# Retiming of the attention batches, the unit-1 query and key scores, the first gate normalisations and the ScalarE table loads in the fused attention, gMLP and PEER kernel

A Trainium2 kernel in raw Bass, reviewed for correctness before it was run.

## The reference

~~~python
import math
import jax, jax.numpy as jnp
from jax import lax
import numpy as np
D_MODEL = 1024
BATCH = 1
SEQ = 512
DEPTH = 1
ATTN_HEADS = 8
ATTN_HEAD_DIM = 64
ATTN_WIDTH = ATTN_HEADS * ATTN_HEAD_DIM
GMLP_GROUPS = 8
GMLP_GROUP_DIM = 64
GMLP_WIDTH = GMLP_GROUPS * GMLP_GROUP_DIM
MIX_WIDTH = ATTN_WIDTH + GMLP_WIDTH
IN_COLS = 3 * ATTN_WIDTH + 2 * GMLP_WIDTH
Q_BLOCK = 128
GMLP_CHUNK = 128
PEER_HEADS = 8
PEER_N_KEYS = 128
PEER_N_EXPERTS = PEER_N_KEYS * PEER_N_KEYS
PEER_QUERY_DIM = 256
PEER_HALF = PEER_QUERY_DIM // 2
PEER_TOPK = 16
PEER_TOKEN_BLOCK = 128
PLE_DIM = 256
LN_EPS = 1e-5
DEEPNORM_ALPHA = (2.0 * DEPTH) ** 0.25
DEEPNORM_BETA = (8.0 * DEPTH) ** -0.25
kernel_name = "hybrid_sb_attn_gmlp_peer_deepnorm"
def layer_norm(x, g, b):
    xf = x.astype(jnp.float32)
    mu = jnp.mean(xf, axis=-1, keepdims=True)
    var = jnp.mean(jnp.square(xf - mu), axis=-1, keepdims=True)
    y = (xf - mu) * lax.rsqrt(var + LN_EPS)
    return (y * g.astype(jnp.float32) + b.astype(jnp.float32)).astype(x.dtype)
def rms_norm(x, g):
    xf = x.astype(jnp.float32)
    y = xf * lax.rsqrt(jnp.mean(jnp.square(xf), axis=-1, keepdims=True) + LN_EPS)
    return (y * g.astype(jnp.float32)).astype(x.dtype)
def stick_breaking_attention(q, k, v):
    B, S, H, dh = q.shape
    nb = S // Q_BLOCK
    qh = q.transpose(0, 2, 1, 3)
    kh = k.transpose(0, 2, 1, 3)
    vh = v.transpose(0, 2, 1, 3)
    q_blocks = qh.reshape(B, H, nb, Q_BLOCK, dh).transpose(2, 0, 1, 3, 4)
    starts = jnp.arange(nb, dtype=jnp.int32) * Q_BLOCK
    scale = 1.0 / math.sqrt(dh)
    s_idx = jnp.arange(S, dtype=jnp.int32)
    def block(args):
        qb, start = args
        z = jnp.einsum('bhtd,bhsd->bhts', qb, kh).astype(jnp.float32) * scale
        t_idx = start + jnp.arange(Q_BLOCK, dtype=jnp.int32)
        mask = s_idx[None, :] < t_idx[:, None]
        log_beta = jax.nn.log_sigmoid(z)
        log_1m_beta = jnp.where(mask, jax.nn.log_sigmoid(-z), 0.0)
        suffix = lax.cumsum(log_1m_beta, axis=3, reverse=True) - log_1m_beta
        a = jnp.where(mask, jnp.exp(log_beta + suffix), 0.0)
        return jnp.einsum('bhts,bhsd->bhtd', a.astype(vh.dtype), vh)
    out = lax.map(block, (q_blocks, starts))
    return out.transpose(1, 0, 3, 2, 4).reshape(B, S, H * dh)
def gmlp_spatial_gating(u, v, vn_g, vn_b, w_s, b_s):
    B, S, _ = v.shape
    nc = S // GMLP_CHUNK
    v = layer_norm(v, vn_g, vn_b)
    vc = v.reshape(B, nc, GMLP_CHUNK, GMLP_GROUPS, GMLP_GROUP_DIM)
    causal = jnp.tril(jnp.ones((GMLP_CHUNK, GMLP_CHUNK), dtype=w_s.dtype))
    mixed = jnp.einsum('gts,bcsgd->bctgd', w_s * causal[None], vc)
    mixed = mixed + b_s.T[None, None, :, :, None]
    return u * mixed.reshape(B, S, GMLP_WIDTH)
def peer(x, w_q, sub_keys, u_tab, v_tab):
    B, S, D = x.shape
    q = (x @ w_q).reshape(B, S, PEER_HEADS, 2, PEER_HALF)
    scores = jnp.einsum('bshpk,hpnk->bshpn', q, sub_keys).astype(jnp.float32)
    s1, i1 = lax.top_k(scores[:, :, :, 0, :], PEER_TOPK)
    s2, i2 = lax.top_k(scores[:, :, :, 1, :], PEER_TOPK)
    cand = (s1[..., :, None] + s2[..., None, :]).reshape(B, S, PEER_HEADS, PEER_TOPK * PEER_TOPK)
    top_s, top_c = lax.top_k(cand, PEER_TOPK)
    ia = top_c // PEER_TOPK
    ib = top_c % PEER_TOPK
    ids = (jnp.take_along_axis(i1, ia, axis=-1) * PEER_N_KEYS
           + jnp.take_along_axis(i2, ib, axis=-1))
    gates = jax.nn.softmax(top_s, axis=-1).astype(x.dtype)
    T = B * S
    nblk = T // PEER_TOKEN_BLOCK
    xt = x.reshape(nblk, PEER_TOKEN_BLOCK, D)
    idt = ids.reshape(nblk, PEER_TOKEN_BLOCK, PEER_HEADS, PEER_TOPK)
    gt = gates.reshape(nblk, PEER_TOKEN_BLOCK, PEER_HEADS, PEER_TOPK)
    def block(args):
        xb, idb, gb = args
        ue = jnp.take(u_tab, idb, axis=0)
        h = jnp.einsum('thkd,td->thk', ue, xb)
        act = gb * jax.nn.gelu(h, approximate=False)
        ve = jnp.take(v_tab, idb, axis=0)
        return jnp.einsum('thk,thkd->td', act, ve)
    out = lax.map(block, (xt, idt, gt))
    return out.reshape(B, S, D)
def setup_inputs(seed: int = 0) -> dict:
    key = jax.random.key(seed)
    ks = jax.random.split(key, 24)
    f32 = jnp.float32
    n = lambda k, shape, s: jax.random.normal(k, shape, f32) * s
    L = DEPTH
    return {
        "x": n(ks[0], (BATCH, SEQ, D_MODEL), 1.0),
        "p": n(ks[1], (DEPTH, BATCH, SEQ, PLE_DIM), 1.0),
        "w_in": n(ks[2], (L, D_MODEL, IN_COLS), D_MODEL ** -0.5),
        "attn_out_g": 1.0 + n(ks[3], (L, ATTN_WIDTH), 0.05),
        "gmlp_vn_g": 1.0 + n(ks[4], (L, GMLP_WIDTH), 0.05),
        "gmlp_vn_b": n(ks[5], (L, GMLP_WIDTH), 0.02),
        "gmlp_ws": n(ks[6], (L, GMLP_GROUPS, GMLP_CHUNK, GMLP_CHUNK), GMLP_CHUNK ** -0.5),
        "gmlp_bs": 1.0 + n(ks[7], (L, GMLP_GROUPS, GMLP_CHUNK), 0.1),
        "gmlp_out_g": 1.0 + n(ks[8], (L, GMLP_WIDTH), 0.05),
        "w_out": n(ks[9], (L, MIX_WIDTH, D_MODEL), MIX_WIDTH ** -0.5 * DEEPNORM_BETA),
        "ln1_g": 1.0 + n(ks[10], (L, D_MODEL), 0.05),
        "ln1_b": n(ks[11], (L, D_MODEL), 0.02),
        "peer_wq": n(ks[12], (L, D_MODEL, PEER_HEADS * PEER_QUERY_DIM), D_MODEL ** -0.5),
        "peer_subkeys": n(ks[13], (L, PEER_HEADS, 2, PEER_N_KEYS, PEER_HALF), PEER_HALF ** -0.5),
        "peer_u": n(ks[14], (L, PEER_N_EXPERTS, D_MODEL), D_MODEL ** -0.5),
        "peer_v": n(ks[15], (L, PEER_N_EXPERTS, D_MODEL), DEEPNORM_BETA),
        "ln2_g": 1.0 + n(ks[16], (L, D_MODEL), 0.05),
        "ln2_b": n(ks[17], (L, D_MODEL), 0.02),
        "ple_wproj": n(ks[18], (L, PLE_DIM, D_MODEL), PLE_DIM ** -0.5 * DEEPNORM_BETA),
        "ple_wgate": n(ks[19], (L, D_MODEL, D_MODEL), D_MODEL ** -0.5),
        "ple_bgate": n(ks[20], (L, D_MODEL), 0.02),
        "ln3_g": 1.0 + n(ks[21], (L, D_MODEL), 0.05),
        "ln3_b": n(ks[22], (L, D_MODEL), 0.02),
    }
def reference(x, p, w_in, attn_out_g, gmlp_vn_g, gmlp_vn_b, gmlp_ws, gmlp_bs, gmlp_out_g, w_out,
              ln1_g, ln1_b, peer_wq, peer_subkeys, peer_u, peer_v, ln2_g, ln2_b,
              ple_wproj, ple_wgate, ple_bgate, ln3_g, ln3_b):
    B, S, D = x.shape
    for i in range(DEPTH):
        h = x @ w_in[i]
        q, k, v, gu, gv = jnp.split(
            h, [ATTN_WIDTH, 2 * ATTN_WIDTH, 3 * ATTN_WIDTH, 3 * ATTN_WIDTH + GMLP_WIDTH], axis=-1)
        hs = (B, S, ATTN_HEADS, ATTN_HEAD_DIM)
        attn = stick_breaking_attention(q.reshape(hs), k.reshape(hs), v.reshape(hs))
        attn = rms_norm(attn, attn_out_g[i])
        gm = gmlp_spatial_gating(jax.nn.gelu(gu, approximate=False), jax.nn.gelu(gv, approximate=False),
                                 gmlp_vn_g[i], gmlp_vn_b[i], gmlp_ws[i], gmlp_bs[i])
        gm = rms_norm(gm, gmlp_out_g[i])
        mix = jnp.concatenate([attn, gm], axis=-1) @ w_out[i]
        x = layer_norm(DEEPNORM_ALPHA * x + mix, ln1_g[i], ln1_b[i])
        ffn = peer(x, peer_wq[i], peer_subkeys[i], peer_u[i], peer_v[i])
        x = layer_norm(DEEPNORM_ALPHA * x + ffn, ln2_g[i], ln2_b[i])
        gate = jax.nn.sigmoid(x @ ple_wgate[i] + ple_bgate[i])
        ple = gate * (p[i] @ ple_wproj[i])
        x = layer_norm(DEEPNORM_ALPHA * x + ple, ln3_g[i], ln3_b[i])
    return x
_drawn_inputs = setup_inputs
def setup_inputs(seed=0):
    import zlib
    import numpy as np
    out = dict(_drawn_inputs(seed))
    spreads = {}
    factors = {'gmlp_vn_b': 3.793, 'ln2_b': 2.969, 'ple_bgate': 29.207, 'ln3_b': 2.835}
    for name, (base, spread) in spreads.items():
        noise = np.random.default_rng([zlib.crc32(name.encode()), seed]).standard_normal(out[name].shape)
        drawn = base * np.exp(spread * noise) if base else spread * noise
        out[name] = __import__('jax').numpy.asarray(drawn.astype(out[name].dtype))
    for name, factor in factors.items():
        out[name] = (out[name] * factor).astype(out[name].dtype)
    return out
~~~

## The kernel before

This version passed the check below.

Parts that the change does not touch are left out, as marked.

~~~python
import math
from contextlib import ExitStack
import numpy as np
import concourse.bass as bass
from concourse import mybir
FP32 = mybir.dt.float32
U32 = mybir.dt.uint32
I32 = mybir.dt.int32
ALU = mybir.AluOpType
ACT = mybir.ActivationFunctionType
AX = mybir.AxisListType
P = 128
D = 1024
S = 512
NT = S // P
KD = D // P
AH, DH = 8, 64
AW = AH * DH
G = 8
WB = AW // P
PH, TOPK, NKEY = 8, 16, 128
QD = 256
PLE = 256
EPS = 1e-5
ALPHA = 2.0 ** 0.25
QSCALE = 1.0 / math.sqrt(DH)
NEG = -3.0e38
MASKED = -float(2 ** 30)
SEED = 1597463007.0
RING = 8
GRP = 2
NG = TOPK // GRP
HALF = D // 2
REST = S - P
UNITS = ([(0, h, 0) for h in range(PH)]
         + [(1, 7, 0), (1, 6, 0), (1, 5, 0), (1, 4, 0), (2, 4, 0), (2, 3, 0), (1, 3, 0), (1, 2, 0)]
         + [(2, 2, 0), (3, 2, 0), (3, 1, 0), (2, 1, 0), (1, 1, 0), (1, 0, 0), (2, 0, 0), (3, 0, 0)]
         + [(3, 7, 0), (2, 7, 0), (2, 6, 1), (2, 5, 0), (3, 5, 0), (3, 6, 1), (3, 4, 0), (3, 3, 1)])
NU = len(UNITS)
assert sorted((t, h) for t, h, _ in UNITS) == [(t, h) for t in range(NT) for h in range(PH)]
RUN = []
for _u in range(NU):
    RUN.append(0 if _u == 0 else RUN[-1] + (UNITS[_u][0] != UNITS[_u - 1][0]))
NR = RUN[-1] + 1
RUN_TILE = [UNITS[RUN.index(r)][0] for r in range(NR)]
RUN_END = [NU - 1 - RUN[::-1].index(r) for r in range(NR)]
TAILS = (0, 1, 2, 3)
TAIL_AT = {0: 155, 1: 179, 2: 226}
Y_STATS, GATE_1, EMBED_0, GATE_ARG, Y_RESCALE = 2, 8, 11, 12, 10
Y_VAR = {0: 3, 1: 4, 2: 3}
ADD_0, EMBED_1, ADD_1 = 18, 17, 20
LAST_VAR = {0: 26, 1: 26, 2: 22}
assert RUN_END[NR - 1 - RUN_TILE[::-1].index(1)] == 21 and RUN_END[NR - 1 - RUN_TILE[::-1].index(2)] == 27
def run_bank(r):
    return 2 if r >= 3 and r % 2 else 0
def wq_load(u):
    n, held = 0, None
    fresh = False
    for t, h, b in UNITS[:u + 1]:
        fresh = False
        if b == UNITS[u][2]:
            if h != held:
                n, held, fresh = n + 1, h, True
    return fresh, n
PIECES = (("k", 0), ("k", 1), ("q", 0), ("q", 1), ("k", 2), ("v", 1), ("k", 3), ("q", 2), ("q", 3),
          ("gu", 0), ("gu", 1), ("gu", 2), ("gu", 3), ("v", 2), ("v", 3))
HALF_AT = ((2, 3), (4, 5), (6, 7), (8, 9), (10, 11), (12, 13), (14, 15), (16, 17),
           (19, 20), (21, 22), (23, 24), (25, 27), (28, 29), (30, 32), (33, 35))
NP = len(PIECES)
LAG = 3
WOUT_PARTS = ((0, 2), (2, 4), (4, 6), (6, 7), (7, 8))
MIX_AT = {1: 4, 2: 11, 3: 12}
MIX_BANK = {0: 3, 1: 2, 2: 3, 3: 2}
KEEP_MIX_AT = {1: 7, 2: 13, 3: 14}
BATCHES = ([(0, range(8)), (1, range(4)), (1, range(4, 8))]
           + [(2, (2 * i, 2 * i + 1)) for i in range(4)] + [(3, (2 * i, 2 * i + 1)) for i in range(4)])
Z_AT = (None, 18, 26, 34, 41, 47, 53, 64, 71, 79, 86)
TO_ABS, TO_LOG, TO_SUMS, TO_EXP, TO_SQUARE, TO_KEEP = 2, 2, 4, 6, 7, 9
TILE_LAST = {0: 0, 1: 2, 2: 6, 3: 10}
OUT_AT = {1: 36, 2: 63, 3: 98}
OUT_PARTS = {
    1: dict(p1=1, p2=3, p3=6, p4=7, rms=1, a1=4, a2=5,
            s0=8, a3=9, a4=9, s1=9, mv=11, n0=13, n1=14),
    2: dict(p1=1, p2=2, p3=3, p4=10, rms=1, a1=4, a2=6,
            s0=7, a3=7, a4=14, s1=14, mv=14, n0=15, n1=19),
    3: dict(p1=2, p2=5, p3=6, p4=7, rms=5, a1=6, a2=7,
            s0=8, a3=9, a4=9, s1=11, mv=12, n0=13, n1=19),
}
SPREAD_AT, COLUMNS_AT, PICK_AT, SUMS_AT, SPREAD_SUMS_AT, SCALE_AT = 120, 130, 131, 133, 143, 147
def out_step(t, part):
    return OUT_AT[t] + OUT_PARTS[t][part]
def z_bank(m):
    return 5 if m == 0 else 2
def av_bank(m):
    return 1 if m == 0 else 4
def piece_of(t, i):
    return NP + 7 * (t - 1) + i
def piece_bank(p):
    return 5 + p % 2
class Counter:
    def __init__(self, sem):
        self.sem, self.n = sem, 0
    def inc(self, instruction, by=1):
        instruction.then_inc(self.sem, by)
        self.n += by
def build(nc, a, out):
    ctx = ExitStack()
    with ctx:
        def sb(name, shape, dt=FP32):
            return ctx.enter_context(nc.sbuf_tensor(name, shape, dt))
        def sem(name):
            return ctx.enter_context(nc.semaphore(name))
        ident = sb("ident", [P, P])
        neg_tri = sb("neg_tri", [P, P])
        neg_one = sb("neg_one", [P, P])
        neg_mask = sb("neg_mask", [P, P])
# ... lines 117 to 229 left out
        ps = ctx.enter_context(nc.psum_tensor("ps", [P, 8, 512], FP32))
# ... lines 231 to 433 left out
        def _(pool):
# ... lines 435 to 456 left out
            def gather_unit(u):
                if u:
                    pool.wait_ge(ids_ready, u + 2)
                for c in range(TOPK):
                    if u == 0 and c in (0, TOPK // 2):
                        pool.wait_ge(ids_ready, 1 + c // (TOPK // 2))
                    if u == 0 and c == 0:
                        pool.wait_ge(score_done, 1)
                    if u == 0 and c == 6:
                        pool.wait_ge(proj_done, 8)
                    if u * TOPK + c >= RING:
                        pool.wait_ge(slot_free, u * TOPK + c - RING + 1)
                    nc.gpsimd.indirect_dma_start(
                        out=rows[:, c % RING, :], out_offset=None, in_=a["uv"][:, :],
                        in_offset=bass.IndirectOffsetOnAxis(ap=ids[:, u % 4, c:c + 1], axis=0),
                    ).then_inc(rows_in[c % RING], 16)
# ... lines 473 to 475 left out
        def _(pe):
# ... lines 477 to 610 left out
            def transposes(bank, src, j):
# ... lines 612 to 614 left out
                return i
            def query(u):
                t, h, b = UNITS[u]
                pe.wait_ge(wq_in[b], 16 * wq_load(u)[1])
# ... lines 619 to 721 left out
            def piece_half(p, half):
                kind, b = PIECES[p]
                if half == 0 and p >= 2:
                    wait_taken(p - 2)
                if kind == "v":
# ... lines 727 to 768 left out
            def weight_sums(j, k0):
                if k0 == 0 and j == 0:
                    pe.wait_ge(tail_in, 16 * 3)
                    pe.wait_ge(cols_kept, 1)
# ... lines 773 to 787 left out
            def gate_product(i, c0, c1, k0, k1, bank, place=0):
                t = TAILS[i]
                if bank in (4, 5) and k0 == 0:
                    pe.wait_ge(y_read, i + 1)
                for k in range(k0, k1):
# ... lines 793 to 813 left out
            def background(step):
# ... lines 815 to 821 left out
                for m in range(1, len(BATCHES)):
                    if step == Z_AT[m] + TO_EXP:
                        weigh_values(m)
                for m in range(1, len(BATCHES)):
                    if step == Z_AT[m]:
                        open_scores(m)
                    if step == Z_AT[m] + TO_SUMS:
                        subtract_sums(m)
                for t in range(1, NT):
# ... lines 831 to 851 left out
                for i in range(NT - 1):
                    b = TAIL_AT[TAILS[i]]
                    if step == b:
                        y_transposes(i)
                    if step == b + 1 and i == 0:
                        pe.wait_ge(bias_kept, 2)
                    if step in (b + 1, b + 2):
                        gate_product(i, 0, HALF, 4 * (step - b - 1), 4 * (step - b), 6)
                    if step in (b + GATE_1, b + GATE_1 + 1):
                        k = 4 * (step - b - GATE_1)
                        gate_product(i, HALF, D, k, k + 4, 4)
                    if step == b + EMBED_0:
                        embedding_product(i, 0, 5)
                    if step == b + EMBED_1:
                        pe.wait_ge(gate_arg, 2 * i + 1)
                        embedding_product(i, 1, 6)
                if step == NU * NG - 6:
                    pe.wait_ge(run_added, NR - 1)
                    for j in range(2):
                        embedding_product(NT - 1, j, 2 - run_bank(NR - 1) + j)
            def combine(u, c):
                r = RUN[u]
                first = c == 0 and (u == 0 or RUN[u - 1] != r)
                last = c == TOPK - 1 and u == RUN_END[r]
                if first and r:
                    pe.wait_ge(run_added, r if r < 3 else r - 1)
                very_last = u * TOPK + c + 1 == NU * TOPK
                if not very_last:
                    pe.wait_ge(scaled, u * TOPK + c + 1)
                for k in range(KD):
                    if very_last and k % 4 == 0:
                        pe.wait_ge(last_scaled, k // 4 + 1)
                    i = mm(ps[:, run_bank(r) + k // 4, (k % 4) * P:(k % 4 + 1) * P],
                           rows[:, c % RING, D + k * P:D + (k + 1) * P], ident[:, :], is_transpose=True,
                           start=(first and k % 4 == 0), stop=last, skip_group_check=True)
                    if very_last and k % 4 == 3:
                        i.then_inc(last_summed, 1)
                if not very_last:
                    i.then_inc(slot_free, 1)
            for u in range(NU):
                for c in range(TOPK):
                    combine(u, c)
                    if u == 0 and c == 1:
                        query(1)
                    if u == 0 and c == 3:
                        pe.wait_ge(subk_in, 16)
                        key_scores(1)
                    if c == 10 and u + 2 < NU:
                        query(u + 2)
                    if c == 12 and u + 2 < NU:
                        key_scores(u + 2)
                    if c % 2:
                        background(u * NG + c // 2)
            last = NT - 1
            quarters = [(c * QD, (c + 1) * QD, (6, 7, run_bank(NR - 1), run_bank(NR - 1) + 1)[c]) for c in range(4)]
            pe.wait_ge(ple_used, 2 * last)
            pe.wait_ge(score_used, NU)
            for c, (c0, c1, bank) in enumerate(quarters):
                if c == 0:
                    pe.wait_ge(run_added, NR)
                gate_product(last, c0, c1, 0, KD // 2, bank)
                if c == 0:
                    y_transposes(last)
            for c, (c0, c1, bank) in enumerate(quarters):
                gate_product(last, c0, c1, KD // 2, KD, bank)
        @block.scalar
        def _(act):
            fn = nc.scalar.activation
            def sizes(m):
                e = e_0 if m == 0 else e_buf[(m - 1) % 2]
                t, heads = BATCHES[m]
                w = len(heads) // 2 * (t + 1) * P
                act.wait_ge(z_done, m + 1)
                if m >= 3:
                    act.wait_ge(av_done, m - 1)
                fn(e[:, :, 0:w], ps[:, z_bank(m):z_bank(m) + 2, 0:w], ACT.Abs).then_inc(act_at, 1)
            def log_terms(m):
                e = e_0 if m == 0 else e_buf[(m - 1) % 2]
                t, heads = BATCHES[m]
                w = len(heads) // 2 * (t + 1) * P
                act.wait_ge(act_at, 2 * m + 1)
                fn(e[:, :, 0:w], e[:, :, 0:w], ACT.Exp, scale=-1.0).then_inc(act_at, 1)
                act.wait_ge(act_at, 2 * m + 2)
                fn(e[:, :, 0:w], e[:, :, 0:w], ACT.Ln, bias=1.0).then_inc(log_ready, 1)
# ... lines 936 to 954 left out
            def scale_x(t):
                act.wait_ge(x_in[t], 16)
                fn(x1[t], x1[t], ACT.Copy, scale=ALPHA).then_inc(x_scaled, 1)
            def keep_gv(t):
                act.wait_ge(proj_done, 3 if t == 0 else 5 + t)
                fn(gv[t], ps[:, 2 if t == 0 else 1 + t, :], ACT.Gelu).then_inc(gv_kept, 1)
            def keep_query(u):
                act.wait_ge(q_done, u + 1)
                act.wait_ge(score_done, u)
# ... lines 964 to 969 left out
            def keep_x1T(t, j):
# ... lines 971 to 974 left out
                else:
                    p = piece_of(t, 5 + j)
                    act.wait_ge(piece_done, p + 1)
                    fn(dst, blocks(piece_bank(p)), ACT.Copy).then_inc(piece_taken[p % 2], 1)
            act.preload_act_table_set("natural_log_exp_and_others")
            act.wait_ge(proj_done, 2)
            fn(q_tok0, ps[:, 1, :], ACT.Copy, scale=QSCALE).then_inc(q0_tok, 1)
            act.wait_ge(q0_tr, 1)
            fn(q_0, blocks(4), ACT.Copy).then_inc(q0_kept, 1)
            sizes(0)
            log_terms(0)
            keep_gv(0)
            act.preload_act_table_set("natural_log_exp_and_others")
            exp_args(0)
            act.wait_ge(cols0_tr, 1)
            fn(cols0[:, :], ps[:, 0, 0:2 * KD + G], ACT.Copy).then_inc(cols0_kept, 1)
            act.wait_ge(av_done, 1)
            fn(squares_0, ps[:, av_bank(0), :], ACT.Square, accum_out=ssq0[:, 0:1]).then_inc(attn_sq, 1)
            scale_x(0)
            act.wait_ge(proj_done, 5)
            fn(gu_0, ps[:, 0, :], ACT.Gelu).then_inc(gu0_kept, 1)
            act.wait_ge(gm_ready, 1)
            act.wait_ge(attn_sq, 1)
            fn(squares_0, gu_0, ACT.Square, accum_out=ssq0[:, 1:2]).then_inc(gm_sq, 1)
            for k in range(KD):
                act.wait_ge(pre_tr, k // 4 + 1)
                fn(pre_T[:, k, 0:P], ps[:, (4, 7)[k // 4], k % 4 * P:(k % 4 + 1) * P], ACT.Copy,
                   scale=ln1_cols[:, k:k + 1]).then_inc(pre_kept, 1)
            for half in range(2):
                act.wait_ge(q_done if half else query0_done, 1)
                fn(pre_q[:, half, :], ps[:, 5 + half, 0:P + 2], ACT.Copy).then_inc(pre_q_kept, 1)
                if half == 0:
                    act.wait_ge(pre_rows_done, 1)
                    fn(pre_rows[:, 0:NKEY], ps[0:2, 2, 0:NKEY], ACT.Copy).then_inc(pre_rows_kept, 1)
            act.wait_ge(fix0_tr, 1)
            fn(fix0T, ps[0:2, 4, 0:P], ACT.Copy).then_inc(fix0_kept, 1)
            act.wait_ge(pre_rows_done, 2)
            fn(pre_rows[:, NKEY:2 * NKEY], ps[0:2, 2, NKEY:2 * NKEY], ACT.Copy).then_inc(pre_rows_kept, 1)
            keep_gv(1)
            keep_gv(2)
            act.preload_act_table_set("natural_log_exp_and_others")
            gate_exp(0)
            keep_gv(3)
            keep_x1T(0, 0)
            keep_x1T(0, 1)
            def keep_piece(p):
                kind, b = PIECES[p]
                act.wait_ge(piece_done, p + 1)
                src = ps[:, piece_bank(p), 0:REST].rearrange("p (t n) -> p t n", t=3)
                if kind == "q":
                    fn(q_rest[:, :, b, :], src, ACT.Copy, scale=QSCALE).then_inc(piece_taken[p % 2], 1)
                else:
                    fn(gu_rest[:, :, b, :], src, ACT.Gelu).then_inc(piece_taken[p % 2], 1)
            def keep_gain(i):
                act.wait_ge(gain_spread, i + 1)
                fn(gains[i], pair(4), ACT.Copy, scale=-1.0).then_inc(gain_kept, 1)
            def keep_sums():
                act.wait_ge(sums_done, 2)
                fn(sum_rows, pair(4)[0:2, :], ACT.Copy).then_inc(sums_kept, 1)
            def keep_bias(j):
                act.wait_ge(bias_spread, j + 1)
                fn(gate_bias[:, j * HALF:(j + 1) * HALF], ps[:, 6, :], ACT.Copy).then_inc(bias_kept, 1)
            def keep_columns():
                act.wait_ge(cols_done, 1)
                fn(gcols[:, :, :], ps[:, 6, 0:2 * KD].rearrange("p (i k) -> p k i", i=2), ACT.Copy).then_inc(cols_kept, 1)
            def gate_sigmoid(i, n, c0, c1):
                act.wait_ge(gate_arg, 2 * i + n + 1)
                fn(gate[:, c0:c1], gate[:, c0:c1], ACT.Sigmoid).then_inc(gate_ready, 1)
            def activate(u, g):
                i = u % 4
                ends = u == NU - 1 and g == NG - 1
                cols = slice(g * GRP, (g + 1) * GRP - ends)
                act.wait_ge(dots_done, u * TOPK + cols.stop)
                if g == 0:
                    act.wait_ge(gates_ready, u + 1)
                fn(gel[:, i, cols], hid[:, i, cols], ACT.Gelu).then_inc(gel_ready, 1)
                act.wait_ge(gel_ready, u * NG + g + 1)
                for c in range(cols.start, cols.stop):
                    fn(actv[:, i, c:c + 1], gel[:, i, c:c + 1], ACT.Copy, scale=gates[:, i, c:c + 1])\
                        .then_inc(actv_ready, 1)
                for c in range(cols.start, cols.stop):
                    act.wait_ge(actv_ready, u * TOPK + c + 1)
# ... lines 1057 to 1062 left out
            def background(step):
                for p in range(NP):
                    if PIECES[p][0] in ("q", "gu") and step == HALF_AT[p][1] + LAG:
                        keep_piece(p)
                for m in range(1, len(BATCHES)):
                    if step == Z_AT[m] + TO_SQUARE:
                        square_attn(m)
                for t in range(1, NT):
                    if step == OUT_AT[t] - 2:
                        square_gm(t)
                    if step == OUT_AT[t] + 2:
                        scale_x(t)
                    for j in range(2):
                        if step == out_step(t, f"n{j}") + 2:
                            keep_x1T(t, j)
                for m in range(1, len(BATCHES)):
                    if step == Z_AT[m] + TO_ABS:
                        sizes(m)
                for i in range(len(gains)):
                    if step == SPREAD_AT + 2 + 2 * i:
                        keep_gain(i)
                if step == COLUMNS_AT + 2:
                    keep_columns()
                if step == SUMS_AT + KD + 1:
                    keep_sums()
                for j in range(2):
                    if step == SPREAD_SUMS_AT + 3 + 4 * j:
                        keep_bias(j)
                for i in range(NT - 1):
                    b = TAIL_AT[TAILS[i]]
                    if step == b + GATE_ARG + 1:
                        gate_sigmoid(i, 0, 0, HALF)
                        gate_sigmoid(i, 1, HALF, D)
                logs = [m for m in range(1, len(BATCHES)) if step == Z_AT[m] + TO_LOG]
                exps = [m for m in range(1, len(BATCHES)) if step == Z_AT[m] + TO_EXP]
                ranked = step % NG == (5 if step >= NG else 7) and step // NG + 1 < NU
                if logs or exps or ranked:
                    act.preload_act_table_set("natural_log_exp_and_others")
                if ranked:
                    gate_exp(step // NG + 1)
                for m in exps:
                    exp_args(m)
                for m in logs:
                    log_terms(m)
            for u in range(NU):
                for g in range(NG):
                    activate(u, g)
                    if u == 0 and g == 1:
                        keep_query(1)
                    if g == 6 and u + 2 < NU:
                        keep_query(u + 2)
                    background(u * NG + g)
            for c in range(4):
                gate_sigmoid(NT - 1, c, c * QD, (c + 1) * QD)
        @block.vector
        def _(dve):
            v = nc.vector
            seen = Counter(dve_at)
            def step(ins):
                seen.inc(ins)
                dve.wait_ge(dve_at, seen.n)
            def rsqrt(n, out_):
                var, y, w = var_e[:, 0:n], rinv[:, 0:n], rtmp[:, 0:n]
                if n == 1:
                    minus_half = rtmp[:, 1:2]
                    v.tensor_scalar(minus_half, var, -0.5, None, ALU.mult)
                step(v.tensor_scalar(rbits[:, 0:n], var.bitcast(I32), 1, None, ALU.arith_shift_right))
                step(v.tensor_scalar(y.bitcast(I32), rbits[:, 0:n], -1.0, SEED, ALU.mult, ALU.add))
                for i in range(3):
                    if n == 1:
                        step(v.scalar_tensor_tensor(out=w, in0=y, scalar=minus_half, in1=y, op0=ALU.mult,
                                                    op1=ALU.mult))
                    else:
                        step(v.tensor_tensor(w, y, y, ALU.mult))
                        step(v.scalar_tensor_tensor(out=w, in0=w, scalar=-0.5, in1=var, op0=ALU.mult, op1=ALU.mult))
                    step(v.scalar_tensor_tensor(out=out_ if i == 2 else y, in0=w, scalar=1.5, in1=y,
                                                op0=ALU.add, op1=ALU.mult))
            def half_stats(src, j):
                step(v.bn_stats(stats[:, j, :], src))
            def mean_var(n=2):
                step(v.bn_aggr(aggr[:, :], stats[:, 0:n, :]))
                step(v.tensor_scalar_add(var_e[:, 0:1], aggr[:, 1:2], EPS))
                rsqrt(1, rstd[:, 0:1])
            def centre(dst, src, g):
                step(v.scalar_tensor_tensor(out=dst, in0=src, scalar=aggr[:, 0:1], in1=g,
                                            op0=ALU.subtract, op1=ALU.mult))
            def rescale_half(src, b, j, done):
                cols = slice(j * HALF, (j + 1) * HALF)
# ... lines 1151 to 1224 left out
            def rank_rest(u):
# ... lines 1226 to 1228 left out
                step(v.max_index(out=besti[:, 8:16], in_max=best[:, i, 8:16], in_values=cleft))
                v.tensor_scalar(negmax[:, i:i + 1], best[:, i, 0:1], -1.0, None, ALU.mult)
                v.tensor_scalar(nib[:, 0, :], besti[:, :], 4, None, ALU.logical_shift_right)
                step(v.tensor_scalar(nib[:, 1, :], besti[:, :], 15, None, ALU.bitwise_and))
                step(v.tensor_copy(nibf[:, :, :], nib[:, :, :]))
            def rank_ids(u):
# ... lines 1235 to 1243 left out
            def rank_first():
# ... lines 1245 to 1250 left out
                for part in range(2):
# ... lines 1252 to 1254 left out
                    step(v.max_index(out=besti[:, r], in_max=best[:, 0, r], in_values=src))
                    v.tensor_scalar(nib[:, 0, r], besti[:, r], 4, None, ALU.logical_shift_right)
                    step(v.tensor_scalar(nib[:, 1, r], besti[:, r], 15, None, ALU.bitwise_and))
                    step(v.tensor_copy(nibf[:, :, r], nib[:, :, r]))
                    want = nibf[:, :, r].unsqueeze(3).to_broadcast([P, 2, n, TOPK])
# ... lines 1260 to 1264 left out
                    if part:
                        step(v.tensor_scalar(best[:, 0, :], best[:, 0, :], rstd[:, 0:1], None, ALU.mult))
                        step(v.tensor_scalar(negmax[:, 0:1], best[:, 0, 0:1], -1.0, None, ALU.mult))
                    v.scalar_tensor_tensor(out=ids[:, 0, r], in0=pick[:, 0, r], scalar=float(NKEY),
                                           in1=pick[:, 1, r], op0=ALU.mult, op1=ALU.add).then_inc(ids_ready, 1)
                    if part == 0:
                        step(v.match_replace(out=cleft, in_to_replace=best[:, 0, r], in_values=cand, imm_value=NEG))
            def norm_gates(u):
                i = u % 4
                dve.wait_ge(exp_ready, u + 1)
                step(v.reciprocal(erec[:, i:i + 1], esum[:, i:i + 1]))
                v.tensor_scalar(gates[:, i, :], expv[:, i, :], erec[:, i:i + 1], None, ALU.mult)\
                    .then_inc(gates_ready, 1)
            dve.wait_ge(proj_done, 1)
# ... lines 1279 to 1285 left out
            dve.wait_ge(proj_done, 4)
            v.tensor_copy(v_tok[:, 0, :], ps[:, 7, :]).then_inc(v0_kept, 1)
            dve.wait_ge(attn_sq, 1)
            rms_0(0)
            v.tensor_scalar(attn_tok0, ps[:, av_bank(0), :], rsn[:, 0:1], None, ALU.mult).then_inc(attn0_scaled, 1)
            dve.wait_ge(cols0_kept, 1)
            v.tensor_copy(pre_T[:, :, P:P + 2], ln1_cols.rearrange("p (i k) -> p k i", i=2)).then_inc(pre_cols_ready, 1)
            dve.wait_ge(mixed_done, 1)
            bias = bs_0.unsqueeze(2).to_broadcast([P, G, DH])
            step(v.tensor_tensor(mixed_0.rearrange("p (g n) -> p g n", g=G),
                                 ps[:, MIX_BANK[0], :].rearrange("p (g n) -> p g n", g=G), bias, ALU.add))
            dve.wait_ge(gain_cols_in, 32)
            dve.wait_ge(attn0_tr, 1)
            v.tensor_tensor(attnT[0], blocks(4), gA[:, :].unsqueeze(2).to_broadcast([P, WB, P]), ALU.mult)\
                .then_inc(attn_kept, 1)
            dve.wait_ge(gu0_kept, 1)
            v.tensor_tensor(gu_0, mixed_0, gu_0, ALU.mult).then_inc(gm_ready, 1)
            dve.wait_ge(gm_sq, 1)
            rms_0(1)
            v.tensor_scalar(gu_0, gu_0, rsn[:, 1:2], None, ALU.mult).then_inc(gm0_scaled, 1)
            dve.wait_ge(gm0_tr, 1)
            v.tensor_tensor(gmT[0], blocks(7), gG[:, :].unsqueeze(2).to_broadcast([P, WB, P]), ALU.mult)\
                .then_inc(gm_kept, 1)
            dve.wait_ge(x_scaled, 1)
            for j in range(2):
                half = x1[0][:, j * HALF:(j + 1) * HALF]
                dve.wait_ge(out0_done, j + 1)
                v.tensor_tensor(half, ps[:, 5 + j, :], half, ALU.add).then_inc(pre_ready, 1)
            for j in range(2):
                dve.wait_ge(pre_ready, j + 1)
                half_stats(x1[0][:, j * HALF:(j + 1) * HALF], j)
            mean_var()
            v.tensor_scalar(fix0[:, 0:1], aggr[:, 0:1], -1.0, None, ALU.mult)
            v.tensor_tensor(fix0[:, 1:2], var_e[:, 0:1], rstd[:, 0:1], ALU.mult).then_inc(fix0_ready, 1)
            rank_keys(0, 0)
            rank_keys(0, 1)
            rank_first()
            dve.wait_ge(ln1_in, 32)
            normed_halves(x1[0], ln1_g, ln1_b, x1_ready)
            norm_gates(0)
            def dots(u, g):
                i, t = u % 4, UNITS[u][0]
                for c in range(g * GRP, (g + 1) * GRP):
                    r = rows[:, c % RING, 0:D]
                    dve.wait_ge(rows_in[c % RING], u * (16 * TOPK // RING) + 16 * (c // RING + 1))
                    v.tensor_tensor_reduce(out=r, in0=r, in1=x1[t], scale=1.0, scalar=0.0,
                                           op0=ALU.mult, op1=ALU.add,
                                           accum_out=hid[:, i, c:c + 1]).then_inc(dots_done, 1)
            def keep_piece(p):
                kind, b = PIECES[p]
                dve.wait_ge(piece_done, p + 1)
                if kind == "k":
                    v.tensor_copy(kT[:, b, P:S], ps[:, piece_bank(p), 0:REST]).then_inc(piece_taken[p % 2], 1)
                else:
                    v.tensor_copy(v_tok[:, b, :], ps[:, piece_bank(p), :]).then_inc(piece_taken[p % 2], 1)
            def keep_mix(t):
                if t == 1:
                    dve.wait_ge(bs_in, 32)
                dve.wait_ge(mixed_done, t + 1)
                v.tensor_tensor(gv[t].rearrange("p (b n) -> p b n", b=WB), blocks(MIX_BANK[t]), bs_b, ALU.add)\
                    .then_inc(mixed_kept, 1)
            def make_gm(t):
                if t == 1:
                    for p in (11, 12):
                        dve.wait_ge(piece_taken[p % 2], p // 2 + 1)
                    dve.wait_ge(mixed_kept, NT - 1)
                v.tensor_tensor(gmT[t], gv[t].rearrange("p (b n) -> p b n", b=WB), gmT[t], ALU.mult)\
                    .then_inc(gm_ready, 1)
            def add_piece(t, i):
                p = piece_of(t, i)
                j = (i - 1) // 2
                half = x1[t][:, j * HALF:(j + 1) * HALF]
                dve.wait_ge(piece_done, p + 1)
                if i == 1:
                    dve.wait_ge(x_scaled, t + 1)
                if i in (2, 4):
                    dve.wait_ge(piece_taken[(p - 1) % 2], (p - 1) // 2 + 1)
                n = 2 * t + i % 2
                v.scalar_tensor_tensor(out=half, in0=ps[:, piece_bank(p), :], scalar=rsn[:, n:n + 1], in1=half,
# ... lines 1365 to 1418 left out
            def background(at_step):
                for p in range(NP):
                    if PIECES[p][0] in ("k", "v") and at_step == HALF_AT[p][1] + LAG:
                        keep_piece(p)
                if at_step == 0:
# ... lines 1424 to 1434 left out
                for m in range(1, len(BATCHES)):
                    if at_step == Z_AT[m] + TO_SUMS:
                        soft_part(m)
                    if at_step == Z_AT[m] + TO_KEEP:
                        keep_attn(m)
                for t in range(1, NT):
# ... lines 1441 to 1447 left out
                    for i in range(1, 5):
                        if at_step == out_step(t, f"a{i}"):
                            add_piece(t, i)
                        if i in (2, 4) and at_step == out_step(t, f"s{i // 2 - 1}"):
                            p = piece_of(t, i)
                            dve.wait_ge(piece_taken[p % 2], p // 2 + 1)
                            half_stats(x1[t][:, (i // 2 - 1) * HALF:i // 2 * HALF], i // 2 - 1)
                    if at_step == out_step(t, "mv"):
                        mean_var()
                    for j in range(2):
                        if at_step == out_step(t, f"n{j}"):
                            normed_half(x1[t], ln1_g, ln1_b, j, x1_ready)
                if at_step == PICK_AT:
                    pick_rows()
                for k in range(KD):
                    if at_step == SCALE_AT + k:
                        scale_gate(k)
                for i in range(NT - 1):
                    b = TAIL_AT[TAILS[i]]
                    if at_step == b + Y_STATS:
                        y_stats(i)
                    if at_step == b + Y_VAR[TAILS[i]]:
                        mean_var()
                    if at_step == b + Y_VAR[TAILS[i]] + 1:
                        y_centre(i)
                    if at_step == b + Y_RESCALE:
                        y_rescale(i)
                    if at_step == b + GATE_ARG:
                        gate_args(i, 0, 0, HALF, 6)
                        gate_args(i, 1, HALF, D, 4)
                    if at_step == b + ADD_0:
                        add_embedding(i, 0, 0, HALF, 5, 0, 0)
                    if at_step == b + ADD_1:
                        add_embedding(i, 1, HALF, D, 6, 0, 1)
                    b += LAST_VAR[TAILS[i]]
                    if at_step == b:
                        mean_var()
                    if at_step in (b + 1, b + 2):
                        normed_half(x2[TAILS[i]], ln3_g, ln3_b, at_step - b - 1, out_ready)
            for u in range(NU):
                for g in range(NG):
                    dots(u, g)
                    if u and RUN[u] != RUN[u - 1] and g == (0 if RUN[u] < 3 else 1 if RUN_END[RUN[u - 1]] in (21, 27) else 5):
                        add_run(RUN[u - 1])
                    if u + 1 < NU:
                        first = 0 if u else 2
                        if g in (first, first + 1):
                            rank_keys(u + 1, g - first)
                        if g == first + 2:
                            rank_sums(u + 1)
                        if g == first + 3:
                            rank_rest(u + 1)
                        if g == first + 4:
                            rank_ids(u + 1)
                    if u == 1 and g == 0:
                        norm_gates(1)
                    if 0 < u < NU - 1 and g == 6:
                        norm_gates(u + 1)
                    background(u * NG + g)
            last = NT - 1
            free = 2 - run_bank(NR - 1)
            c, i = TOPK - 1, (NU - 1) % 4
            dve.wait_ge(gel_ready, NU * NG + 1)
            for j in range(2):
                r = rows[:, c % RING, D + j * HALF:D + (j + 1) * HALF]
                v.tensor_scalar(r, r, gel[:, i, c:c + 1], gates[:, i, c:c + 1], ALU.mult, ALU.mult)\
                    .then_inc(last_scaled, 1)
            add_run(NR - 1)
            y_stats(last)
            mean_var()
            y_centre(last)
            y_rescale(last)
            for c in range(5):
                if c < 4:
                    gate_args(last, c, c * QD, (c + 1) * QD, (6, 7, run_bank(NR - 1), run_bank(NR - 1) + 1)[c])
                if c:
                    add_embedding(last, c - 1, (c - 1) * QD, c * QD, free + (c - 1) // 2, (c - 1) % 2 * QD, c - 1)
            mean_var(4)
            normed_halves(x2[TAILS[last]], ln3_g, ln3_b, out_ready)
def kernel(**inputs):
    import concourse.bacc as _bacc
    from concourse.bass_utils import run_bass_kernel_spmd as _run
    f = {k: np.asarray(x) for k, x in inputs.items()}
    def chunks(w):
        return w.reshape(-1, P, w.shape[-1]).transpose(1, 0, 2)
    def blocks(w):
        return w.reshape(KD, P, WB, P).transpose(1, 2, 0, 3).reshape(P, -1)
    w = f["w_in"][0]
    x = f["x"][0]
    arrays = {
        "xT": chunks(x.T),
        "x": x.reshape(NT, P, D).transpose(1, 0, 2),
        "w_q": blocks(w[:, 0:AW]),
        "w_k": blocks(w[:, AW:2 * AW]),
        "w_v": chunks(w[:, 2 * AW:3 * AW]).reshape(P, -1),
# ... lines 1543 to 1560 left out
    for name, array in arrays.items():
        data[f"in_{name}"] = np.ascontiguousarray(array)
        aps[name] = nc.dram_tensor(f"in_{name}", array.shape, FP32, kind="ExternalInput").ap()
    out = nc.dram_tensor("out_0", (1, S, D), FP32, kind="ExternalOutput").ap()
# ... lines 1565 to 1567 left out
~~~

## The change

The change shortens the start of the expert phase and reduces activation-table switching on ScalarE. The query and key scores of unit 1 are issued earlier on TensorE and kept earlier on ScalarE, and the gate normalisation of unit 0 moves behind the first dot products. The first four background attention batches start one step later, so that for three of them the log terms share a step with a gate exponential. The Gelu table set is preloaded after each exp/ln burst in ScalarE's `background`, so the load falls in a gap instead of in front of the next Gelu.

~~~diff
--- before.py
+++ after.py
@@ -73,9 +73,9 @@
 MIX_BANK = {0: 3, 1: 2, 2: 3, 3: 2}
 KEEP_MIX_AT = {1: 7, 2: 13, 3: 14}
 BATCHES = ([(0, range(8)), (1, range(4)), (1, range(4, 8))]
            + [(2, (2 * i, 2 * i + 1)) for i in range(4)] + [(3, (2 * i, 2 * i + 1)) for i in range(4)])
-Z_AT = (None, 18, 26, 34, 41, 47, 53, 64, 71, 79, 86)
+Z_AT = (None, 19, 27, 35, 42, 47, 53, 64, 71, 79, 86)
 TO_ABS, TO_LOG, TO_SUMS, TO_EXP, TO_SQUARE, TO_KEEP = 2, 2, 4, 6, 7, 9
 TILE_LAST = {0: 0, 1: 2, 2: 6, 3: 10}
 OUT_AT = {1: 36, 2: 63, 3: 98}
 OUT_PARTS = {
@@ -889,12 +889,12 @@
                 if not very_last:
                     i.then_inc(slot_free, 1)
             for u in range(NU):
                 for c in range(TOPK):
+                    if u == 0 and c == 0:
+                        query(1)
                     combine(u, c)
                     if u == 0 and c == 1:
-                        query(1)
-                    if u == 0 and c == 3:
                         pe.wait_ge(subk_in, 16)
                         key_scores(1)
                     if c == 10 and u + 2 < NU:
                         query(u + 2)
@@ -1010,11 +1010,11 @@
             fn(fix0T, ps[0:2, 4, 0:P], ACT.Copy).then_inc(fix0_kept, 1)
             act.wait_ge(pre_rows_done, 2)
             fn(pre_rows[:, NKEY:2 * NKEY], ps[0:2, 2, NKEY:2 * NKEY], ACT.Copy).then_inc(pre_rows_kept, 1)
             keep_gv(1)
-            keep_gv(2)
             act.preload_act_table_set("natural_log_exp_and_others")
             gate_exp(0)
+            keep_gv(2)
             keep_gv(3)
             keep_x1T(0, 0)
             keep_x1T(0, 1)
             def keep_piece(p):
@@ -1103,13 +1103,15 @@
                 for m in exps:
                     exp_args(m)
                 for m in logs:
                     log_terms(m)
+                if logs or exps or ranked:
+                    act.preload_act_table_set("gelu_and_others")
             for u in range(NU):
                 for g in range(NG):
+                    if u == 0 and g == 0:
+                        keep_query(1)
                     activate(u, g)
-                    if u == 0 and g == 1:
-                        keep_query(1)
                     if g == 6 and u + 2 < NU:
                         keep_query(u + 2)
                     background(u * NG + g)
             for c in range(4):
@@ -1321,9 +1323,8 @@
             rank_keys(0, 1)
             rank_first()
             dve.wait_ge(ln1_in, 32)
             normed_halves(x1[0], ln1_g, ln1_b, x1_ready)
-            norm_gates(0)
             def dots(u, g):
                 i, t = u % 4, UNITS[u][0]
                 for c in range(g * GRP, (g + 1) * GRP):
                     r = rows[:, c % RING, 0:D]
@@ -1485,9 +1486,13 @@
                     if at_step in (b + 1, b + 2):
                         normed_half(x2[TAILS[i]], ln3_g, ln3_b, at_step - b - 1, out_ready)
             for u in range(NU):
                 for g in range(NG):
+                    if u == 1 and g == 0:
+                        norm_gates(1)
                     dots(u, g)
+                    if u == 0 and g == 0:
+                        norm_gates(0)
                     if u and RUN[u] != RUN[u - 1] and g == (0 if RUN[u] < 3 else 1 if RUN_END[RUN[u - 1]] in (21, 27) else 5):
                         add_run(RUN[u - 1])
                     if u + 1 < NU:
                         first = 0 if u else 2
@@ -1498,10 +1503,8 @@
                         if g == first + 3:
                             rank_rest(u + 1)
                         if g == first + 4:
                             rank_ids(u + 1)
-                    if u == 1 and g == 0:
-                        norm_gates(1)
                     if 0 < u < NU - 1 and g == 6:
                         norm_gates(u + 1)
                     background(u * NG + g)
             last = NT - 1
~~~

## The check

The check is the build for the chip, then a run in the instruction-level simulator with its race detector on. The run must end, and the outputs must be finite and agree with the reference within bounds. The ways it can end:

A. it passes
B. a data race: two accesses to the same memory (SBUF, PSUM or DRAM) that nothing orders, a PSUM bank conflict among them
C. a semaphore race: a wait that different increments can meet, or an increment or clear that is not ordered with a wait and can change what the wait sees
D. deadlock or hang: instructions wait on each other for ever, whether the build finds the cycle, the simulator stops, or the run times out
E. NaN or inf turns up in an output or on the way
F. wrong values: finite, but they differ from the reference by more than the check allows
G. a read of memory that was never written or still holds another tile's data, or an access out of bounds
H. the build refuses the kernel: no space, an operand or instruction that the hardware rules do not allow, or a check of the builder such as low-precision accumulation
I. the chip stops the program with an error

## The review, before the run

**Spacing of the attention batches (least trust).** Batches 1 to 10 all put their scores in `z_bank(m)` = 2, that is banks 2 and 3.
- Batch m is opened by TensorE at `Z_AT[m]`. ScalarE finishes with the bank in `exp_args(m)` at `Z_AT[m] + 6`.
- The old gaps were 8, 8, 7, 6, 6, 11, 7, 8, 7, so none was below `TO_EXP`. In a shared step `weigh_values(m)` came before `open_scores(m+1)`.
- The new starts 42 and 47 leave a gap of 5. TensorE reaches `open_scores(5)` at step 47, while `exp_args(4)` and `weigh_values(4)` are at step 48.
- Program order therefore no longer protects the bank. The combine chain does not either: `scaled` at step 47 only proves that ScalarE finished its background of step 46.
- Safety needs a wait inside `open_scores` on the previous batch's exponentials. That body is not in the excerpt. Without the wait, this is a PSUM race on banks 2 and 3.
- The visible style favours an explicit wait: `sizes` has `act.wait_ge(av_done, m - 1)`, and `gate_product` waits on `y_read`.

**If that wait exists, does it deadlock?**
- TensorE stops after `combine(5, 15)`, with `slot_free` = 96. Pool needs 89 to 96 for columns 0 to 7 of unit 6, so those gathers proceed.
- `dots(6, 0)` runs. `rank_keys(7, 0)` needs `key_scores(7)`, which was issued at unit 5, c = 12.
- `activate(6, 0)` needs `gates_ready` 7, from step 46. ScalarE then runs `exp_args(4)`, and its sums were issued by TensorE at step 46. There is no cycle.

**Other batch interactions.**
- `e_buf` has two copies. `sizes(5)` at step 49 waits for `av_done` 4, issued at step 41. Safe.
- Bank 4: `keep_attn(4)` is at step 51 and `weigh_values(5)` at 53, so the order is kept.
- `keep_attn(2)` moves to step 36, equal to `OUT_AT[1]`. The first output product part is at 37, and VectorE needs nothing from TensorE's step 36 to get there. No cycle.
- `square_attn(2)` now shares step 34 with `square_gm(1)`, both on ScalarE and in a fixed order.

**query(1) and keep_query(1).**
- TensorE now issues `query(1)` before `combine(0, 0)`. ScalarE waits for `q_done` 2 before `activate(0, 0)`, and `combine(0, 0)` needs that activation through `scaled`. The order query, keep, activate, combine has no cycle.
- `wq_load(1)` gives count 2 on buffer 0. That load should need only the consumption of query 0.
- `query(1)` loses the incidental cover of `scaled` ≥ 2 for x1T of tile 0, so it needs its own wait on `keep_x1T(0, *)`. That wait is not shown. Any overwrite of the unit-0 score bank is covered if the x1 transposes wait for `x1_ready`, which VectorE raises after `rank_first`.
- `key_scores(1)` at c = 1 still waits for `subk_in`. Only two combines and `background(0)` are skipped, and no piece or mix starts at step 0.

**Gate normalisation.**
- `norm_gates(0)` follows `dots(0, 0)`. `activate(0, 0)` waits for both `dots_done` 2 and `gates_ready` 1, and the dots do not need the gates.
- `norm_gates(1)` precedes `dots(1, 0)` and needs `exp_ready` 2. `gate_exp(1)` is in ScalarE step 7, after `activate(0, 7)`, which needs only `dots_done` 16. The increments stay in unit order.

**keep_gv(2) after gate_exp(0).** The `gv_kept` sequence stays 0, 1, 2, 3. `gate_exp(0)` depends on the unit-0 ranking, which in the visible code uses no later gv tile. Bank 3 is held a little longer, and its next listed use is the mix at step 11.

**Table preload.** The Trainium skill's page "ScalarE: Activation LUTs" lists `gelu_and_others` as a set and says that cheap functions such as copy are in every set. The build inserts any missing load, so values do not change.

**Numerics, shapes, dtypes.** No operand, slice or dtype is altered.

Chances: A 62%, B 21%, C 2%, D 6%, E 1%, F 4%, G 2%, H 2%, I 0%.

Forecast: A.

## The result

The version failed with a data race.

~~~text
RaceCondition: Single-core race (core 0)
READ(arena) without proper synchronization with prior op WRITE(arena) which is DVE instruction #99, but this READ is only synchronized with DVE instructions through #98.
Prior Instruction I-11666 : DVE TensorScalarPtr wait:S[dve_at]>=71 out=[dt.float32@arena_set+37376:[[50688, 128], [1, 512]]] in=[dt.float32@arena_set+37376:[[50688, 128], [1, 512]], dt.float32@rstd_set:[[1, 128], [1, 1]], dt.float32@arena_set+50176:[[50688, 128], [1, 512]]] op0=AluOpType.mult reverse0=False op1=AluOpType.add reverse1=False apply_transpose=False is_tensor_scalar_addr=False is_scalar_tensor_tensor=True is_tensor_tensor_scan=False negate_second_output=False  update:S[x1_ready]++1
Current Instruction I-11668 : DVE TENSOR_TENSOR_REDUCE wait:S[rows_in0]>=16 out=[dt.float32@arena_set:[[50688, 128], [1, 1024]], dt.float32@hid_set:[[64, 128], [1, 1]]] in=[dt.float32@arena_set:[[50688, 128], [1, 1024]], dt.float32@arena_set+36864:[[50688, 128], [1, 1024]], 0, 1] isa_opcode=174 verify=True op_name=TENSOR_TENSOR_REDUCE rd1_en=True subdim=0 shape=CustomDveShape.TTSS imm2=0.0 row=1 perf_max=0 stateful=False 
~~~

## The repair

A later version passed the same check. Against the failing version:

~~~diff
--- before.py
+++ after.py
@@ -68,19 +68,19 @@
            (19, 20), (21, 22), (23, 24), (25, 27), (28, 29), (30, 32), (33, 35))
 NP = len(PIECES)
 LAG = 3
 WOUT_PARTS = ((0, 2), (2, 4), (4, 6), (6, 7), (7, 8))
 MIX_AT = {1: 4, 2: 11, 3: 12}
 MIX_BANK = {0: 3, 1: 2, 2: 3, 3: 2}
 KEEP_MIX_AT = {1: 7, 2: 13, 3: 14}
 BATCHES = ([(0, range(8)), (1, range(4)), (1, range(4, 8))]
            + [(2, (2 * i, 2 * i + 1)) for i in range(4)] + [(3, (2 * i, 2 * i + 1)) for i in range(4)])
-Z_AT = (None, 19, 27, 35, 42, 47, 53, 64, 71, 79, 86)
+Z_AT = (None, 19, 27, 35, 41, 47, 53, 64, 71, 79, 86)
 TO_ABS, TO_LOG, TO_SUMS, TO_EXP, TO_SQUARE, TO_KEEP = 2, 2, 4, 6, 7, 9
 TILE_LAST = {0: 0, 1: 2, 2: 6, 3: 10}
 OUT_AT = {1: 36, 2: 63, 3: 98}
 OUT_PARTS = {
     1: dict(p1=1, p2=3, p3=6, p4=7, rms=1, a1=4, a2=5,
             s0=8, a3=9, a4=9, s1=9, mv=11, n0=13, n1=14),
     2: dict(p1=1, p2=2, p3=3, p4=10, rms=1, a1=4, a2=6,
             s0=7, a3=7, a4=14, s1=14, mv=14, n0=15, n1=19),
     3: dict(p1=2, p2=5, p3=6, p4=7, rms=5, a1=6, a2=7,
@@ -1320,18 +1320,20 @@
             v.tensor_scalar(fix0[:, 0:1], aggr[:, 0:1], -1.0, None, ALU.mult)
             v.tensor_tensor(fix0[:, 1:2], var_e[:, 0:1], rstd[:, 0:1], ALU.mult).then_inc(fix0_ready, 1)
             rank_keys(0, 0)
             rank_keys(0, 1)
             rank_first()
             dve.wait_ge(ln1_in, 32)
             normed_halves(x1[0], ln1_g, ln1_b, x1_ready)
             def dots(u, g):
                 i, t = u % 4, UNITS[u][0]
+                if u == 0 and g == 0:
+                    dve.wait_ge(x1_ready, 2)
                 for c in range(g * GRP, (g + 1) * GRP):
                     r = rows[:, c % RING, 0:D]
                     dve.wait_ge(rows_in[c % RING], u * (16 * TOPK // RING) + 16 * (c // RING + 1))
                     v.tensor_tensor_reduce(out=r, in0=r, in1=x1[t], scale=1.0, scalar=0.0,
                                            op0=ALU.mult, op1=ALU.add,
                                            accum_out=hid[:, i, c:c + 1]).then_inc(dots_done, 1)
             def keep_piece(p):
                 kind, b = PIECES[p]
                 dve.wait_ge(piece_done, p + 1)
~~~

## Which parts matter

Each of these was run through the same check:

- only the part of the repair at lines 77 to 77 (from `Z_AT = (None, 19, 27, 35, 42, 47, 53, 64, 71, 79, 86)`) of the failing version: failed with a data race, as before
- only the part of the repair at lines 1329 to 1329 (from `for c in range(g * GRP, (g + 1) * GRP):`) of the failing version: passed the check

## Why

**The fault.** VectorE reads the second half of `x1[0]` with nothing that makes it wait for its own write of that half.

In the version before the change, VectorE's order at the start of the expert phase was:

1. `normed_halves(x1[0], ln1_g, ln1_b, x1_ready)`
2. `norm_gates(0)`
3. `dots(0, 0)`, which reads `x1[t]` as `in1`

`norm_gates` contains `step(v.reciprocal(erec[:, i:i + 1], esum[:, i:i + 1]))`. `step` increments `dve_at` on that instruction and then executes `dve.wait_ge(dve_at, seen.n)`. The reciprocal comes after the normalisation writes in the VectorE stream, so waiting for it also ordered those writes before the dots. No line stated that duty.

The change moves `norm_gates(0)` behind `dots(0, 0)`. Between the last normalisation write and the first dot product there is then no wait on VectorE's own progress. The only wait there is on `rows_in[c % RING]`. That gather follows from `ids_ready`, which `rank_first` raises before `normed_halves`, so it says nothing about `x1[0]`.

**How this matches the message.**
- I-11666 writes `arena_set+37376`, 512 columns, and updates `x1_ready`. The reader's `in1` starts at `arena_set+36864` with 1024 columns, and 36864 + 512 = 37376. So the write is the second half of `x1[0]`.
- The reader waits for `rows_in0` at 16. In `dots` the threshold is `u * 32 + 16 * (c // 8 + 1)`, which is 16 on slot 0 only for u = 0, c = 0. It is the very first dot product.
- The writer waits for `dve_at` at 71, so the step in front of it is complete. Its own completion goes only to `x1_ready`, which VectorE does not wait for here. That agrees with "only synchronized with DVE instructions through #98" against a writer numbered #99.

**The repair.** The line that counts is `dve.wait_ge(x1_ready, 2)` under `if u == 0 and g == 0:` in `dots`. The other VectorE updates of `x1_ready` shown come from `normed_half` in `background`, later in the same stream, so, as far as the printed code shows, a value of 2 at this point means that both halves of tile 0 are written. The later dot products on tile 0 follow it in program order and are covered as well. This adds the missing order on the data itself; it does not merely hide the report. Applied alone, the part at line 1329 passed the check.

**What is unrelated.** The `Z_AT` entry going from 42 back to 41 has nothing to do with this failure. Applied alone it failed with a data race as before, and the wait alone passed with 42 still in place. The moves of `query(1)`, `key_scores(1)`, `keep_query(1)`, `keep_gv(2)` and `norm_gates(1)`, and the added table preloads, remain in the version that passes.

**Not settled.** The bodies of `normed_halves` and of the first-half write are not printed, so the exact instruction in #98 is unknown. Putting `norm_gates(0)` back in front of `dots(0, 0)` should also restore the order, but that was not run.

## On a chip

The Trainium skill's page "VectorE: DVE Perf Modes" says that consecutive VectorE instructions without a semaphore are not safe for a read after a write, and that a reader of the columns written last was measured stale, so the missing order is a real hazard. Whether this instance would give wrong values is not shown: the dot product streams 512 earlier columns before it reaches the half in question, and it may also be held by the gather, so the writes may well have landed by then.

## The review in hindsight

The gap is in "Gate normalisation": "`norm_gates(0)` follows `dots(0, 0)`. `activate(0, 0)` waits for both `dots_done` 2 and `gates_ready` 1, and the dots do not need the gates." Those statements hold, but the paragraph looked at what the gates need, who consumes them and the order of increments. It did not ask whether the moved call carried ordering for its neighbours.

The printed code showed that it could. `step` ends in `dve.wait_ge(dve_at, seen.n)`, and `norm_gates` contains a `step`. The line just above the removed call is `normed_halves(x1[0], ln1_g, ln1_b, x1_ready)`, and `dots` reads `x1[t]` after waiting only for `rows_in`. The body of `normed_halves` is left out, but its `x1_ready` argument suggested that completion is signalled there. The kernel also waits on itself elsewhere, with `dve.wait_ge(pre_ready, j + 1)` before `half_stats`.

The review did ask about lost "incidental cover", but for `query(1)` on TensorE, not for `norm_gates(0)` on VectorE. The place it trusted least was the gap between `Z_AT` 42 and 47. The run with the wait alone kept 42 and passed, so that place was not the fault.

## What to carry to other kernels

When a call moves within one engine's stream, list the waits inside it as well as the values it makes, and ask which earlier writes those waits covered for the instructions that followed. On VectorE, program order does not protect a read of what the previous instruction wrote, so every such pair needs a wait or an explicit drain that covers the writer. Where that order comes from an unrelated helper's wait, put an explicit wait on the data's own semaphore at the reader, as the repair does with `x1_ready`.
